# A change to a kernel

A Trainium2 kernel in raw Bass. Each change is traced through the code before it is run; then its result is given, and at the end why.

## The inputs

From the reference program:

~~~python
D_MODEL = 1024
BATCH = 1
SEQ = 256
DEPTH = 4
N_MIXERS = 3
N_A = (DEPTH + 2) // 3
N_B = (DEPTH + 1) // 3
N_C = DEPTH // 3
N_HEADS = 16
HEAD_DIM = D_MODEL // N_HEADS
D_FF = ((8 * D_MODEL // 3 + 127) // 128) * 128
ROPE_THETA = 500000.0
ROT_DIM = HEAD_DIM // 4
Q_BLOCK = 128
EPS = 1e-6
NEG = -1e30
MOBA_BLOCK = 256
MOBA_TOPK = 3
MOBA_Q_CHUNK = 32
MLA_Q_RANK = 384
MLA_KV_RANK = 256
MLA_NOPE = 64
MLA_ROPE = 32
MLA_V = 64
MLA_IN = MLA_Q_RANK + MLA_KV_RANK + MLA_ROPE
DEPTH_2 = 2
H_A = 4
DH_A = 64
W_A = H_A * 2 * DH_A
ROPE_THETA_2 = 10000.0
H_B = 8
N_B_2 = 64
W_B = H_B * N_B_2
R_W = 64
R_A = 64
R_G = 160
RWKV_LN_EPS = 64e-5
H_C = 4
DK_C = 128
DV_C = 128
W_C = H_C * DK_C
HGRN_CHUNK = 32
D_FF_2 = 2816
N_MOD = 9
P_A = 3 * W_A
P_B = 3 * W_B + R_W + R_A + R_G
P_C = 4 * W_C
P_G = 3 * D_MODEL
P_TOTAL = P_A + P_B + P_C + P_G
_drawn_inputs = setup_inputs
def setup_inputs(seed=0):
    out = dict(first_inputs(seed))
    for name, value in second_inputs(seed + 1).items():
        if name != "x":
            out[name + "_2"] = value
    return out
def setup_inputs(seed=0):
    import zlib
    import numpy as np
    out = dict(_drawn_inputs(seed))
    spreads = {}
    factors = {'norm_ffn1': 3.247,
     'norm_ffn2': 3.848,
     'mla_q_norm': 8.0,
     'mla_kv_norm': 8.0,
     'final_norm': 2.759,
     'norm_w_2': 6.021,
     'qk_norm_w_2': 22.105,
     'lambda_qk_2': 5.908,
     'subln_w_2': 200.0,
     'rwkv_w2_2': 4.087,
     'rwkv_a0_2': 8.0,
     'rwkv_k_k_2': 200.0,
     'rwkv_k_a_2': 4.399,
     'rwkv_ln_w_2': 200.0,
     'rwkv_ln_b_2': 200.0,
     'hgrn_lower_bounds_2': 8.0,
     'hgrn_norm_w_2': 37.126}
    for name, (base, spread) in spreads.items():
        noise = np.random.default_rng([zlib.crc32(name.encode()), seed]).standard_normal(out[name].shape)
        drawn = base * np.exp(spread * noise) if base else spread * noise
        out[name] = __import__('jax').numpy.asarray(drawn.astype(out[name].dtype))
    for name, factor in factors.items():
        out[name] = (out[name] * factor).astype(out[name].dtype)
    return out
~~~

## The kernel

This version passes the check below. Parts that the changes do not touch are left out, as marked.

~~~python
import math
from contextlib import ExitStack
import numpy as np
import concourse.bass as bass
from concourse import mybir
F32 = mybir.dt.float32
F32R = mybir.dt.float32r
I32 = mybir.dt.int32
ALU = mybir.AluOpType
ACT = mybir.ActivationFunctionType
AX = mybir.AxisListType
P = 128
D = 1024
KC = D // P
SEQ = 256
NT = SEQ // P
# ... lines 17 to 44 left out
BC = W_B // P
# ... lines 46 to 49 left out
VEC_2 = {}
# ... lines 51 to 54 left out
    VEC_2[_name] = _row
# ... lines 56 to 68 left out
    def half(self, per, add=0):
# ... lines 70 to 83 left out
    def at(self, layer, name, k=0):
        return self.sem, layer * len(self.order) + self.first[name] + k
    def next(self, name):
        assert self.order[self.raised % len(self.order)] == name, (name, self.raised)
        self.raised += 1
        return self.sem, 1
# ... lines 90 to 93 left out
        self.even = 0
# ... lines 95 to 103 left out
        self.lin = 0
# ... lines 105 to 133 left out
def program(nc, A, out):
    ctx = ExitStack()
    with ctx:
# ... lines 137 to 140 left out
        bank = [ctx.enter_context(nc.psum_tensor(f"bank{i}", [P, 512], F32)) for i in range(8)]
        proj_ps = bank[0:2]
        turn_ps = bank[2]
        down_ps = bank[3:7]
        aux_ps = bank[7]
# ... lines 146 to 152 left out
        oT = [o_all[:, i * BC:(i + 1) * BC, :] for i in range(2)]
# ... lines 154 to 208 left out
        vec = sb("vec", [P, 5, P])
# ... lines 210 to 252 left out
        modrow = sb("modrow", [P, 3, D])
# ... lines 254 to 275 left out
        headsum = sb("headsum", [P, P])
# ... lines 277 to 286 left out
        rw_r, rw_k, rw_v_, rw_a = (view(BC, SEQ) for _ in range(4))
        rw_kk, rw_p, rw_t0, rw_t1, rw_t2 = (view(BC, SEQ) for _ in range(5))
        rw_xwa, rw_xg1, rw_xg2 = view(SEQ), view(SEQ), view(SEQ)
# ... lines 290 to 338 left out
        ev_even, ev_odd = sem("ev_even"), sem("ev_odd")
# ... lines 340 to 350 left out
        ln_ev = sem("ln_ev")
# ... lines 352 to 367 left out
        rw_v = Events(sem("rwkv_vector"), ("kk_sq", 1), ("rk", 1), ("expo", 1), ("scaled", 1),
                      ("mats", 16), ("xt", 4), ("x", 4 * LV), ("un0", 1), ("state_c", 1), ("un1", 1),
                      ("ln_ss", 1), ("ln", 1), ("out", 1))
        rw_pe = Events(sem("rwkv_tensor"), ("lora", 1), ("kk_ss", 1), ("vtok", 1), ("bonus", 1), ("kb_turn", 1),
# ... lines 372 to 375 left out
        inv_copied = Events(sem("inverse_copied"), ("copy", 4 * (LV - 1)))
        rw_act = Events(sem("rwkv_scalar"), ("lora_in", 1), ("lora_out", 1), ("kk_norm", 1), ("vtok_c", 1),
# ... lines 378 to 418 left out
        def _(pool):
# ... lines 420 to 535 left out
            for l in range(DEPTH_2):
# ... lines 537 to 547 left out
                for s in range(4 * LV):
# ... lines 549 to 551 left out
                    else:
                        pool.wait_ge(*rw_v.at(l, "mats", 8 * (u // 2) + 7))
# ... lines 554 to 556 left out
                pool.wait_ge(*rw_v.at(l, "ln_ss"))
# ... lines 558 to 562 left out
        def _(sp):
# ... lines 564 to 638 left out
            def linear(w, blocks):
                kc = w.shape[0] // P
                for lo, width in blocks:
                    st = Step(n.load)
                    room(st)
                    dst = wproj[st.odd][:, 0:kc * width].rearrange("p (c n) -> p c n", c=kc)
                    src = w.rearrange("(c p) n -> p c n", p=P)
                    mid = kc // 2
                    for a, b in ((0, mid), (mid, kc)):
                        sp.dma_start(dst[:, a:b], src[:, a:b, lo:lo + width]).then_inc(w_in[st.odd], DMA)
                    n.load += 1
# ... lines 650 to 672 left out
            def small_loads():
# ... lines 674 to 678 left out
                for l in range(DEPTH_2):
                    whole = 14 * P
                    row(1 + l, VEC_2["mu"], A["rwkv_mu_2"][l, 0:whole])
                    sp.dma_start(vec_row[VEC_2["mu"] + 14:VEC_2["mu"] + 15, 1 + l, 0:P_B - whole],
                                  A["rwkv_mu_2"][l:l + 1, whole:P_B]).then_inc(rest_in, DMA)
                    for name in ("w0", "a0", "k_k", "k_a", "ln_w", "ln_b"):
                        row(1 + l, VEC_2[name], A[f"rwkv_{name}_2"][l])
                    row(1 + l, VEC_2["r_k"], A["rwkv_r_k_2"][l].rearrange("h n -> (h n)"))
                    row(1 + l, VEC_2["subln"], A["subln_w_2"][l])
                    row(1 + l, VEC_2["hnorm"], A["hgrn_norm_w_2"][l])
                    for k in range(DEPTH_2):
                        row(1 + l, VEC_2[f"bound{k}"], A["hgrn_lower_bounds_2"][k])
                    row(1 + l, VEC_2["norm_w"], A["norm_w_2"][l].rearrange("a b -> (a b)"))
# ... lines 692 to 700 left out
            for l in range(DEPTH):
# ... lines 702 to 704 left out
                if l % 3 == 0:
                    more_heads(A["sb_w_qkv"][l // 3])
                    linear(A["sb_w_o"][l // 3], WO_BLOCKS)
                elif l % 3 == 1:
                    more_heads(A["moba_w_qkv"][l // 3])
                    linear(A["moba_w_o"][l // 3], WO_BLOCKS)
                else:
                    linear(A["mla_w_in"][l // 3], MLA_BLOCKS)
                    heads_mla(A["mla_w_uq"][l // 3], A["mla_w_ukv"][l // 3])
                    linear(A["mla_w_o"][l // 3], WO_BLOCKS)
                ffn(*gate_up_1("ffn2_w_gate_up", l), A["ffn2_w_down"][l], True,
                    gate_up_1("ffn1_w_gate_up", l + 1) if l < DEPTH - 1 else gate_up_2(0, 0))
            for l in range(DEPTH_2):
                ffn(*gate_up_2(l, 0), A["ffn_w_down_2"][l, 0], False)
# ... lines 719 to 725 stand in the diff
                        gate_block(l, 4 * i + 2 * h, w, P_A + P_B + P_C + i * D + lo)
                        gate_block(l, 4 * i + 2 * h + 1, A[name][l], lo)
                for h, (lo, width) in enumerate(WO_BLOCKS):
                    gate_block(l, 12 + h, A["w_out_2"][l], lo)
                ffn(*gate_up_2(l, 1), A["ffn_w_down_2"][l, 1], True, gate_up_2(l + 1, 0) if l < DEPTH_2 - 1 else None)
        @block.tensor
        def _(pe):
            n = Counts()
            def turn(kc, at_col=0):
                for g in range((kc + 1) // 2):
                    if g % 2 == 0:
                        ps, done, copied, k = turn_ps, tr_even, ev_even, n.even
                        n.even += 1
                    else:
                        ps, done, copied, k = aux_ps, tr_odd, ev_odd, n.odd
# ... lines 741 to 743 left out
                    for c in range(2 * g, min(2 * g + 2, kc)):
                        for t in range(NT):
                            at = ((c - 2 * g) * NT + t) * P
                            cols = slice(at_col + c * P, at_col + (c + 1) * P)
                            last = nc.tensor.transpose(ps[:, at:at + P], tok[:, t, cols], ident[:, :])
                    last.then_inc(done, 1)
            def turned():
                pe.wait_ge(ev_even, n.even)
                if n.odd:
                    pe.wait_ge(ev_odd, n.odd)
            def turn_x(t, scaled):
# ... lines 755 to 757 left out
                elif n.hidden == 0:
# ... lines 759 to 762 left out
                for h in range(2):
                    for c in range(BC):
                        cols = slice((BC * h + c) * P, (BC * h + c + 1) * P)
                        last = nc.tensor.transpose(down_ps[2 * t + h][:, c * P:(c + 1) * P], src[:, t, cols],
# ... lines 767 to 890 left out
            def linear(src, kc, blocks, mid=None):
                turned()
                for lo, width in blocks:
                    w = Step(n.load)
                    rhs = wproj[w.odd][:, 0:kc * width].rearrange("p (c n) -> p c n", c=kc)
                    for t in range(NT):
                        if n.lin:
                            pe.wait_ge(ln_ev, 2 * n.lin - 1 + t)
                        project(w, t, src, rhs, kc, mid=mid if t == NT - 1 and (lo, width) == blocks[-1] else None)
                    n.loaded(1, 2)
                    n.lin += 1
            mod_ps = down_ps[3][:, 384:384 + MOD_COLS]
            def attend(kind, mid=None):
# ... lines 904 to 954 left out
                def turn_pair(i):
# ... lines 956 to 961 left out
                    if heads_cat:
                        for hd in range(2):
                            ps = (turn_ps, down_ps[2])[hd]
# ... lines 965 to 1145 left out
            def project_f(blocks, banks=proj_ps, free=False):
                for b, (lo, width) in enumerate(blocks):
                    w = Step(n.load)
                    slot = wproj[w.odd][:, 0:KC * width].rearrange("p (c n) -> p c n", c=KC)
                    for half in range(2):
                        if half == 0:
                            pe.wait_ge(w_in[w.odd], n.dmas(w, 2))
                        if not free:
                            pe.wait_ge(ln_ev, 2 * n.lin - 1 + half)
                        for q in range(2 * half, 2 * half + 2):
                            m = min(P, width - q * P)
                            if m <= 0:
                                continue
                            for c in range(KC):
                                last = nc.tensor.matmul(
                                    banks[half][0:m, (q % 2) * SEQ:(q % 2 + 1) * SEQ],
                                    slot[:, c, q * P:q * P + m], xT[:, c, :], start=(c == 0), stop=(c == KC - 1))
                        last.then_inc(proj_done, 1)
                    n.loaded(1, 2)
                    n.lin += 1
            def mod_sums(ps, columns=range(MOD_COLS)):
                if columns[0] == 0:
                    pe.wait_ge(mod_added, n.mod + 1)
                for j in columns:
                    last = nc.tensor.matmul(ps[:, j:j + 1], mod_acc[j // 2][:, j % 2 * P:(j % 2 + 1) * P], ones[:, 0:1],
# ... lines 1171 to 1174 left out
                elif columns[0] == 0:
                    last.then_inc(mod_begun, 1)
            def mod_row(l, k, half):
# ... lines 1178 to 1180 left out
                for c in range(BC):
                    at = (3 * k + 2) * KC + BC * half + c
                    last = nc.tensor.matmul(aux_ps[:, c * P:(c + 1) * P], modcol[:, l, at:at + 1].broadcast_to([P, P]),
                                            ident[:, :], start=True, stop=True)
                last.then_inc(rows_made, 1)
                n.rows += 1
            def token_rows(t, ps):
                w = Step(n.load)
                project(w, t, xT, wproj[w.odd][:, :].rearrange("p (c n) -> p c n", c=KC), KC, ps=ps)
                if t == NT - 1:
# ... lines 1191 to 1201 stand in the diff
                for c in range(BC):
                    dst, cols, g_ps = lora(c)
                    nc.tensor.matmul(down_ps[c // 2][:, dst], lora_w[0:64, 0, cols], rw_xwa[0:64], start=True,
                                     stop=True)
                    nc.tensor.matmul(down_ps[2 + c // 2][:, dst], lora_w[64:128, 0, cols], rw_xwa[64:128],
                                     start=True, stop=True)
                for c in range(BC):
                    dst, cols, g_ps = lora(c)
                    nc.tensor.matmul(g_ps[:, dst], lora_w[:, 1, cols], rw_xg1[:], start=(c % 2 == 0), stop=False,
                                     skip_group_check=True)
                for c in range(BC):
                    dst, cols, g_ps = lora(c)
# ... lines 1214 to 1222 stand in the diff
                def from_state(ps, c, which, start):
                    return nc.tensor.matmul(ps[:, c * P:(c + 1) * P], kr_in[:, c, which, :], state[:, c, :],
                                            start=start and c == 0, stop=not start, skip_group_check=True)
                def of_heads(ps, t, kind, by, start, stop, heads=range(8)):
                    for q in heads:
                        cols = slice(q * N_B, (q + 1) * N_B)
                        last = nc.tensor.matmul(ps[:, cols], mats(t, q)[:, kind], by[:, cols], start=start and q == 0, stop=stop,
                                                skip_group_check=True)
                    return last
                def inverse_times(t):
                    for q in range(8):
                        cols = slice(q * N_B, (q + 1) * N_B)
# ... lines 1235 to 1254 stand in the diff
                pe.wait_ge(*rw_v.at(l, "scaled"))
                for c in range(BC):
                    nc.tensor.transpose(down_ps[2][:, c * P:(c + 1) * P], k_end[:, c, :], ident[:, :])
                    last = nc.tensor.transpose(down_ps[3][:, c * P:(c + 1) * P], b_end[:, c, :], ident[:, :])
                last.then_inc(*rw_pe.next("kb_turn"))
                pe.wait_ge(*rw_act.at(l, "kb_c"))
                for k in range(16):
                    t, q = divmod(k, 8)
                    if k >= 4:
                        pe.wait_ge(*rw_v.at(l, "mats", k - 4))
                    c, base = q // 2, 64 * (q % 2)
                    ps = down_ps[q % 4][:, :].rearrange("p (a b n) -> p a b n", a=2, b=2)
                    rows = slice(base, base + 64)
                    for a, sources in enumerate(((kh, k1), (bh, b1))):
                        for blk, src in enumerate(sources):
                            lo = t * P + blk * BLK
                            last = nc.tensor.matmul(ps[:, a, :, blk * BLK:(blk + 1) * BLK],
                                                    src[rows, c, t * P:(t + 1) * P],
                                                    kr_all[rows, c, :, lo:lo + BLK], start=True, stop=True)
                    last.then_inc(*rw_pe.next("mat"))
                pe.wait_ge(*rw_v.at(l, "mats", 7))
                of_heads(turn_ps, 0, 0, v_tok[:, 0], True, True).then_inc(*rw_pe.next("w0"))
                token_rows(1, aux_ps)
                y_ps = (proj_ps[0], proj_ps[1], turn_ps, aux_ps)
                for u in range(4):
                    pe.wait_ge(*rw_v.at(l, "xt", u))
                    if u == 2:
                        pe.wait_ge(*rw_act.at(l, "wc0"))
                    if u == 3:
                        pe.wait_ge(ln_ev, 2 * n.lin)
                    for q in range(4):
                        last = nc.tensor.transpose(y_ps[u][:, q * P:(q + 1) * P], invT[u][:, q, :], ident[:, :])
                    last.then_inc(*rw_pe.next("x0"))
                def product_with_inverse(s):
                    i, u = divmod(s, 4)
                    if i:
                        pe.wait_ge(*inv_copied.at(l, "copy", s - 4))
                    else:
                        pe.wait_ge(*rw_act.at(l, "x0c", u))
# ... lines 1294 to 1298 left out
                def corrections(s):
                    i, u = divmod(s, 4)
                    pe.wait_ge(*rw_act.at(l, "yc", s))
                    if s >= 2:
                        pe.wait_ge(*rw_v.at(l, "x", s - 2))
# ... lines 1304 to 1307 left out
                def turn_inverse(s):
                    pe.wait_ge(*rw_v.at(l, "x", s))
                    if s >= 2:
                        pe.wait_ge(*inv_copied.at(l, "copy", s - 2))
# ... lines 1312 to 1323 left out
                pe.wait_ge(*rw_v.at(l, "x", 4 * (LV - 1) + 1))
                inverse_times(0)
                of_heads(turn_ps, 1, 0, v_tok[:, 1], True, False)
                pe.wait_ge(*rw_v.at(l, "un0"))
# ... lines 1328 to 1333 left out
                last.then_inc(*rw_pe.next("state"))
                of_heads(proj_ps[0], 0, 1, v_tok[:, 0], True, False)
                of_heads(proj_ps[0], 0, 3, u_neg, False, True, range(4))
                pe.wait_ge(*rw_v.at(l, "state_c"))
                for c in range(BC):
                    last = from_state(turn_ps, c, 0, False)
                last.then_inc(*rw_pe.next("w1"))
                of_heads(proj_ps[0], 0, 3, u_neg, False, True, range(4, 8)).then_inc(*rw_pe.next("o0"))
                for c in range(BC):
                    from_state(proj_ps[1], c, 1, True)
                pe.wait_ge(*rw_v.at(l, "x", 4 * (LV - 1) + 3))
                pe.wait_ge(*rw_act.at(l, "wc1"))
                inverse_times(1)
                of_heads(proj_ps[1], 1, 1, v_tok[:, 1], False, False)
                pe.wait_ge(*rw_v.at(l, "un1"))
                of_heads(proj_ps[1], 1, 3, u_neg, False, True).then_inc(*rw_pe.next("o1"))
            def split_linear(l, b, x, w_x, kc, mid=None):
# ... lines 1351 to 1368 left out
                pe.wait_ge(ln_ev, 2 * n.lin - 1)
# ... lines 1370 to 1372 left out
                pe.wait_ge(ln_ev, 2 * n.lin)
# ... lines 1374 to 1380 left out
            def hgrn(l):
                def values(i):
                    pe.wait_ge(*hg_acc.at(l, "acc", i))
                    if i == 0:
                        pe.wait_ge(ln_ev, 2 * n.lin)
# ... lines 1386 to 1399 left out
                for t in range(NT):
                    pe.wait_ge(*rw_act.at(l, f"oc{t}"))
# ... lines 1402 to 1409 left out
                pe.wait_ge(*rw_v.at(l, "ln"))
# ... lines 1411 to 1418 left out
                for i in range(n_lv):
# ... lines 1420 to 1423 left out
                    banks = down_ps[2:4] if i % 2 == 0 else down_ps[0:2]
# ... lines 1425 to 1488 left out
        def _(act):
# ... lines 1490 to 1506 left out
            def round_columns(f, w, src=None, parts=range(2)):
                src = wproj[w.odd] if src is None else src
                for half in parts:
                    act.wait_ge(f_in[f.odd][half], f.half(2 * DMA, 2 * DMA))
                    cols = slice(half * BC * 512, (half + 1) * BC * 512)
                    nc.scalar.copy(rounded(wproj_hi[w.odd][:, cols]), src[:, cols]).then_inc(cols_hi, 1)
            def round_pair(i, w, parts=range(2)):
                for half in parts:
                    act.wait_ge(pair_in[w.odd][half], i.half(3 * DMA, 3 * DMA))
                    cols = pair_half(half)
                    nc.scalar.copy(rounded(wproj_hi[w.odd][:, cols]), wproj[w.odd][:, cols]).then_inc(pair_hi, 1)
            def round_rows(f):
                act.wait_ge(d_in[f.odd], f.half(DMA, DMA))
                nc.scalar.copy(rounded(wdown_hi[f.odd][:]), wdown[f.odd][:]).then_inc(rows_rounded, 1)
# ... lines 1521 to 1534 left out
            def ffn(scaled, lead, ffn_next, final=False, besides={}, pairs_next=False):
                def step(k, st, w):
# ... lines 1537 to 1555 left out
                    nc.scalar.copy(rounded(actT_hi[st.odd][:, :]), turn_ps[:, :]).then_inc(ff_copied, 1)
# ... lines 1557 to 1581 left out
            def attend(kind):
                def evac(i, w, t):
# ... lines 1584 to 1587 left out
                    width = 448 if kind == "mla" else 384
# ... lines 1589 to 1591 left out
                    else:
                        nc.scalar.copy(pair_qkv(kind, i, n.pair)[:, t, 0:width],
                                       proj_ps[t][:, 0:width]).then_inc(at_ev, 1)
# ... lines 1595 to 1604 left out
                def softplus_tails(i, u):
# ... lines 1606 to 1613 left out
                    for hd in range(2):
                        nc.scalar.activation(soft[:, hd], soft[:, hd], ACT.Ln, bias=1.0).then_inc(sb_soft, 1)
                def weights(i, hd):
# ... lines 1617 to 1619 left out
                    for t in range(NT):
                        last = nc.scalar.activation(score[:, hd, t], score[:, hd, t], ACT.Exp,
                                                    bias=negmax[:, hd, t:t + 1],
# ... lines 1623 to 1627 left out
                def copy_pt(i, hd):
# ... lines 1629 to 1631 left out
                    nc.scalar.copy(probT[:, hd, :], down_ps[2 + hd][:, 0:384]).then_inc(at_ptc, 1)
                def copy_outputs(i, c):
                    act.wait_ge(ot_turned, i.n(1, 1))
                    nc.scalar.copy(o_all[:, bass.ds(c.n(), 1), :].rearrange("p c s -> p (c s)"),
                                   aux_ps[:, SEQ:2 * SEQ]).then_inc(ot_copied, 1)
# ... lines 1637 to 1695 left out
            def skip_linear(blocks):
                n.load += len(blocks)
                n.lin += len(blocks)
# ... lines 1699 to 1701 left out
            def mla():
                for b, (lo, width) in enumerate(MLA_BLOCKS):
                    for t in range(NT):
                        act.wait_ge(proj_done, 2 * n.load + 1 + t)
                        nc.scalar.activation(mla_c[:, t, lo:lo + width], proj_ps[t][:, 0:width], ACT.Copy,
                                             scale=rstd[:, t:t + 1]).then_inc(ln_ev, 1)
# ... lines 1708 to 1714 left out
                    n.lin += 1
                n.rstd += 1
                copy_odd(5, lambda c: mla_gains[:, c:c + 1])
                attend("mla")
                out_proj(KC)
            def keep(dst, banks, halves):
                for half in halves:
                    act.wait_ge(proj_done, 2 * n.load + 1 + half)
                    nc.scalar.copy(dst[:, half * 512:(half + 1) * 512], banks[half][:, :]).then_inc(ln_ev, 1)
                if halves[-1] == 1:
# ... lines 1725 to 1731 stand in the diff
                            m = min(P, width - (2 * half + q) * P)
                            at = 4 * b + 2 * half + q
                            last = nc.scalar.activation(dst[0:m], proj_ps[half][0:m, q * SEQ:(q + 1) * SEQ],
                                                        ACT.Copy, scale=one_less[0:m, at:at + 1])
# ... lines 1736 to 1768 stand in the diff
                nc.scalar.activation(kr_all[:, :, 1], rw_p, ACT.Exp)
                nc.scalar.activation(kh, rw_p, ACT.Exp, scale=-1.0)
                nc.scalar.activation(k1, k1, ACT.Exp)
                nc.scalar.activation(kr_in, kr_in, ACT.Exp)
                nc.scalar.activation(k_end, k_end, ACT.Exp).then_inc(*rw_act.next("exps"))
                keep(f_raw, (turn_ps, aux_ps), range(2))
                keep(g_raw, (down_ps[0], aux_ps), range(1))
                act.wait_ge(*rw_pe.at(l, "kb_turn"))
                nc.scalar.copy(kb_tok[:, 0], down_ps[2][:, :])
                nc.scalar.copy(kb_tok[:, 1], down_ps[3][:, :]).then_inc(*rw_act.next("kb_c"))
                act.wait_ge(*rw_pe.at(l, "w0"))
                nc.scalar.copy(w_tok, turn_ps[:, :]).then_inc(*rw_act.next("wc0"))
                keep(g_raw, (down_ps[0], aux_ps), range(1, 2))
                y_ps = (proj_ps[0], proj_ps[1], turn_ps, aux_ps)
                for u in range(4):
                    act.wait_ge(*rw_pe.at(l, "x0", u))
                    nc.scalar.copy(inv[u].rearrange("p q n -> p (q n)"), y_ps[u][:, :]).then_inc(*rw_act.next("x0c"))
                for s in range(4 * LV):
                    if 3 <= s < 4 * (LV - 1) + 3:
                        act.wait_ge(*inv_turned.at(l, "turn", s - 3))
                        nc.scalar.copy(inv[(s - 3) % 4].rearrange("p q n -> p (q n)"),
                                       down_ps[2 + (s - 3) % 2][:, :]).then_inc(*inv_copied.next("copy"))
                    act.wait_ge(*rw_y.at(l, "y", s))
                    nc.scalar.copy(y_sb[s % 4].rearrange("p q n -> p (q n)"),
                                   y_ps[s % 4][:, :]).then_inc(*rw_act.next("yc"))
                act.wait_ge(*rw_pe.at(l, "w1"))
                nc.scalar.copy(w_tok, turn_ps[:, :]).then_inc(*rw_act.next("wc1"))
                for t in range(NT):
                    act.wait_ge(*rw_pe.at(l, f"o{t}"))
                    nc.scalar.copy(tok[:, t, 0:W_B], proj_ps[t][:, :]).then_inc(*rw_act.next(f"oc{t}"))
            def round_block(l, b, halves=range(2)):
# ... lines 1800 to 1803 left out
                for half in halves:
                    which, count = hybrid_landed(l, b)
                    act.wait_ge(hy_in[which][half], count)
                    chunks = slice(half * kc // 2, (half + 1) * kc // 2)
                    src = raw_and_lo(b, st.odd)[0][:, 0:kc * 512].rearrange("p (c n) -> p c n", c=kc)
                    nc.scalar.copy(rounded(block_hi(b)[:, chunks, :]), src[:, chunks, :]).then_inc(hy_hi, 1)
            def hgrn(l):
# ... lines 1811 to 1815 left out
                nc.scalar.activation(h_t, h_t, ACT.Ln, bias=1.0).then_inc(*hg_ln.next("ln"))
# ... lines 1817 to 1820 left out
                if l > 0:
# ... lines 1822 to 1824 left out
                    nc.scalar.activation(h_t, h_t, ACT.Ln, bias=1.0).then_inc(*hb_ln.next("ln"))
                for i, m in enumerate(LEVELS + [P]):
# ... lines 1827 to 1832 left out
                    if i == 0:
                        act.drain()
                        for t in range(NT):
                            act.wait_ge(proj_done, 2 * n.load + 1 + t)
                            nc.scalar.copy(first_gate[:, t, :], proj_ps[t][:, :]).then_inc(ln_ev, 1)
                        copy_odd(BC, lambda c: vec[:, 1 + l, w + c:w + c + 1],
                                 lambda c: vec[:, 1 + l, b_at + c:b_at + c + 1], oT[1])
                    if i == 1:
                        for half in range(2):
                            chunks = slice(half * BC, (half + 1) * BC)
                            nc.scalar.copy(rounded(xg_hi[:, chunks, :]), xT[:, chunks, :]).then_inc(*parts_hi.next("x"))
                    if i == 2:
                        nc.scalar.copy(rounded(o_hi[0][:]), oT[0][:]).then_inc(*parts_hi.next("o0"))
                    if i == 3:
                        act.wait_ge(*rw_v.at(l, "out"))
                        nc.scalar.copy(rounded(o_hi[1][:]), oT[1][:]).then_inc(*parts_hi.next("o1"))
# ... lines 1849 to 1854 left out
                nc.scalar.activation(first_gate, first_gate, ACT.Sigmoid).then_inc(first_gate_ready, 1)
            def hybrid(l):
# ... lines 1857 to 1860 left out
                for b in range(0, 12, 2):
                    for t in range(NT if b else 0):
                        if t == 0:
                            act.wait_ge(ln_ev, 2 * (n.lin + b))
                        act.wait_ge(proj_done, 2 * (n.load + b) + 1 + t)
                        nc.scalar.activation(gate[:, t, :], proj_ps[t][:, :], ACT.Sigmoid).then_inc(ln_ev, 1)
                    if b == 2:
                        at = VEC_2["hnorm"]
                        for g, (ps, done, seen) in enumerate(((turn_ps, tr_even, n.even), (aux_ps, tr_odd, n.odd))):
                            act.wait_ge(done, seen + 1)
                            nc.scalar.activation(rounded(o_hi[2][:, 2 * g:2 * g + 2, :]),
                                                 ps[:, :].rearrange("p (c s) -> p c s", c=2), ACT.Copy,
                                                 scale=vec[:, 1 + l, at:at + 1]).then_inc(*parts_hi.next("o2"))
# ... lines 1874 to 1879 left out
                for g in range(4):
                    ps, done, seen = ((turn_ps, tr_even, n.even), (aux_ps, tr_odd, n.odd))[g % 2]
                    act.wait_ge(done, seen + 1 + g // 2)
                    nc.scalar.copy(rounded(xg_hi[:, 2 * g:2 * g + 2, :]),
                                   ps[:, :].rearrange("p (c s) -> p c s", c=2)).then_inc(*parts_hi.next("y"))
# ... lines 1885 to 1902 left out
            def conditioning():
                act.wait_ge(vec_ready, 1)
                nc.scalar.activation(cond[:, :], vec[:, 0, VEC_1["c"]:VEC_1["c"] + KC], ACT.Silu).then_inc(cond_ready, 1)
# ... lines 1906 to 1908 left out
            def constants():
# ... lines 1910 to 1914 left out
                nc.scalar.activation(lows[:, 3], lows[:, 3], ACT.Ln, bias=1.0).then_inc(low_s, 1)
# ... lines 1916 to 1956 left out
        def _(v):
# ... lines 1958 to 1976 left out
            def take_x(t, gain, hi_parts=None, rest=True):
                scale, bias = gain
# ... lines 1979 to 2023 left out
            def copy_even(kc, gain=None, bias=None, dst=xT):
                for g in range(0, (kc + 1) // 2, 2):
                    v.wait_ge(tr_even, n.even + 1)
# ... lines 2027 to 2034 left out
                    last.then_inc(ev_even, 1)
# ... lines 2036 to 2251 left out
            def add_linear(blocks, then, gated=False):
                for lo, width in blocks:
                    for t in range(NT):
                        v.wait_ge(proj_done, 2 * n.load + 1 + t)
                        piece = hid[:, t, lo:lo + width]
                        if gated:
                            V.tensor_tensor(tok[:, t, lo:lo + width], proj_ps[t][:, 0:width],
                                            modrow[:, 1, lo:lo + width], ALU.mult).then_inc(ln_ev, 1)
                            v.drain()
                            V.tensor_tensor(piece, piece, tok[:, t, lo:lo + width], ALU.add)
                        else:
                            V.tensor_tensor(piece, piece, proj_ps[t][:, 0:width], ALU.add).then_inc(ln_ev, 1)
# ... lines 2264 to 2302 left out
            def mod_take(ps, a, b):
                at = n.mod * MOD_COLS
                V.tensor_copy(modcol[:].rearrange("p a b -> p (a b)")[:, at + a:at + b],
                              ps[:, a:b]).then_inc(mod_taken, 1)
            def mod_columns(l):
                V.tensor_tensor(modcol[:, l], modcol[:, l], vec[:, 3 + l, 0:MOD_ROWS], ALU.add)
# ... lines 2309 to 2312 left out
                w = vec[:, 1 + l, VEC_2["norm_w"]:VEC_2["norm_w"] + 3 * KC].rearrange("p (a b) -> p a b", a=3)
                return V.scalar_tensor_tensor(modA[:, l], cols[:, :, KC:2 * KC], 1.0, w, ALU.add, ALU.mult)
            def take_row(k, half):
                n.rows += 1
                v.wait_ge(rows_made, n.rows)
                V.tensor_copy(modrow[:, k, half * 512:(half + 1) * 512], aux_ps[:, :]).then_inc(rows_taken, 1)
            def layer_scalars(l):
                mu, ka, sub = VEC_2["mu"], VEC_2["k_a"], VEC_2["subln"]
                V.tensor_scalar(one_less[:, 0:15], vec[:, 1 + l, mu:mu + 15], -1.0, 1.0, ALU.mult, ALU.add)
                V.tensor_scalar(one_less[:, 15:19], vec[:, 1 + l, ka:ka + BC], -1.0, 1.0, ALU.mult, ALU.add)
                V.tensor_scalar(vec[:, 1 + l, sub:sub + 1], vec[:, 1 + l, sub:sub + 1], 1.0 - lam_init(l), None,
# ... lines 2324 to 2334 left out
                        V.tensor_scalar(hf[:, c], hf[:, c], lows[:, 4, c:c + 1], None, ALU.add)
                        V.tensor_scalar(hk[:, c], hk[:, c], lows[:, 2, c:c + 1], None, ALU.mult)
                    v.drain()
                    V.tensor_scalar(h_t, hf, -1.0, None, ALU.mult)
                    v.drain()
                    V.tensor_tensor(h_t, h_t, hf, ALU.max).then_inc(*hb_abs.next("abs"))
            def rwkv(l):
# ... lines 2342 to 2348 stand in the diff
                        for q, dst in shift_places(b, half):
                            m = min(P, width - (2 * half + q) * P)
                            mu = scalars("mu", 4 * b + 2 * half + q)
                            last = V.scalar_tensor_tensor(dst[0:m, 1:SEQ], proj_ps[half][0:m, q * SEQ:(q + 1) * SEQ - 1],
                                                          mu[0:m], dst[0:m, 1:SEQ], ALU.mult, ALU.add)
# ... lines 2354 to 2374 stand in the diff
                v.drain()
                V.tensor_tensor(rw_k, rw_k, rw_t2, ALU.mult)
                V.tensor_tensor(rw_a, rw_a, rw_kk, ALU.mult)
                v.drain()
                for c in range(BC):
                    last = V.scalar_tensor_tensor(rw_t0[:, c], rw_r[:, c], scalars("r_k", c), rw_k[:, c],
                                                  ALU.mult, ALU.mult)
                last.then_inc(*rw_v.next("rk"))
                V.tensor_scalar(rw_t1, rw_t1, -math.exp(-0.5), None, ALU.mult)
                v.drain()
                for c in range(BC):
                    V.tensor_tensor_scan(rw_p[:, c], restart[:, :], rw_t1[:, c], 0.0, ALU.mult, ALU.add)
                v.drain()
                V.tensor_tensor(kr_all[:, :, 0], rw_p, rw_t1, ALU.subtract)
# ... lines 2389 to 2402 left out
                V.tensor_tensor(kr_in[:, :, 1, BLK:P], rw_p[:, :, P + BLK:SEQ], first, ALU.add)\
                    .then_inc(*rw_v.next("expo"))
                v.wait_ge(*rw_pe.at(l, "bonus"))
# ... lines 2406 to 2408 left out
                v.wait_ge(*rw_act.at(l, "exps"))
                V.tensor_tensor(kr_all[:, :, 0], kr_all[:, :, 0], rw_kk, ALU.mult)
                V.tensor_tensor(kr_all[:, :, 1], kr_all[:, :, 1], rw_r, ALU.mult)
                V.tensor_tensor(kr_in[:, :, 0], kr_in[:, :, 0], rw_kk[:, :, P:SEQ], ALU.mult)
                V.tensor_tensor(kr_in[:, :, 1], kr_in[:, :, 1], rw_r[:, :, P:SEQ], ALU.mult)
                V.tensor_tensor(bh, kh, rw_a, ALU.mult)
                V.tensor_tensor(b1, k1, rw_a, ALU.mult)
# ... lines 2416 to 2421 left out
                v.sem_inc(*rw_v.next("scaled"))
                q_n = "p q n -> p (q n)"
                for k in range(16):
                    t, q = divmod(k, 8)
                    v.wait_ge(*rw_pe.at(l, "mat", k))
                    V.tensor_tensor(mats(t, q).rearrange(q_n), down_ps[q % 4][:, :],
                                    prod_mask[:].rearrange("p a b n -> p (a b n)"), ALU.mult)\
                        .then_inc(*rw_v.next("mats"))
# ... lines 2430 to 2434 left out
                for u in range(4):
                    V.tensor_tensor(invT[u], ident[:, :].unsqueeze(1).broadcast_to([P, 4, P]), invT[u],
                                    ALU.subtract).then_inc(*rw_v.next("xt"))
                for s in range(4 * LV):
                    v.wait_ge(*rw_z.at(l, "z", s))
                    x = invT[s % 4].rearrange(q_n)
                    V.tensor_tensor(x, x, down_ps[s % 2][:, :], ALU.subtract).then_inc(*rw_v.next("x"))
                for t in range(NT):
                    if t == 1:
                        v.wait_ge(*rw_pe.at(l, "state"))
                        V.tensor_tensor(state, down_ps[0][:, :].rearrange("p (c n) -> p c n", n=P),
                                        headsum[:, :].unsqueeze(1).broadcast_to([P, BC, P]), ALU.mult)\
                            .then_inc(*rw_v.next("state_c"))
                    v.wait_ge(*rw_pe.at(l, f"u{t}"))
                    V.tensor_scalar(u_neg, aux_ps[:, :], -1.0, None, ALU.mult).then_inc(*rw_v.next(f"un{t}"))
                v.wait_ge(ln_ev, 2 * (n.lin + 3))
# ... lines 2451 to 2454 left out
                v.wait_ge(*rw_act.at(l, "oc1"))
# ... lines 2456 to 2465 left out
                V.tensor_reduce(stats[0], sq, AX.X, ALU.add).then_inc(*rw_v.next("ln_ss"))
                decays(l)
                v.wait_ge(*rw_pool.at(l, "ln_rs"))
                V.tensor_tensor(o, o, stats[1].unsqueeze(3).broadcast_to([P, NT, H_B, N_B]), ALU.mult)\
                    .then_inc(*rw_v.next("ln"))
            def finish_rwkv(l):
                def scalars(name, c):
                    at = VEC_2[name] + c
                    return vec[:, 1 + l, at:at + 1]
# ... lines 2475 to 2481 left out
                V.tensor_tensor(oT[1][:], oT[1][:], oT[2][:], ALU.mult).then_inc(*rw_v.next("out"))
# ... lines 2483 to 2492 left out
            def hgrn(l):
# ... lines 2494 to 2504 left out
                def take(i):
                    v.wait_ge(*hg_s.at(l, "s", i))
                    banks = down_ps[0:2] if i % 2 == 0 else down_ps[2:4]
# ... lines 2508 to 2537 left out
                V.tensor_tensor(rounded(o_lo[0][:]), oT[0][:], o_hi[0][:], ALU.subtract).then_inc(*parts_lo.next("o0"))
# ... lines 2539 to 2553 left out
            def finish_hgrn(l):
# ... lines 2555 to 2562 left out
                V.tensor_tensor(rounded(o_lo[1][:]), oT[1][:], o_hi[1][:], ALU.subtract).then_inc(*parts_lo.next("o1"))
            def last_outputs(l):
# ... lines 2565 to 2571 left out
                v.sem_inc(ev_even, 1)
# ... lines 2573 to 2575 left out
            def hybrid(l, then):
# ... lines 2577 to 2579 left out
                for i in range(3):
                    for h, (lo, width) in enumerate(WO_BLOCKS):
# ... lines 2582 to 2584 left out
                        for t in range(NT):
                            if t == 0 and b == 0:
                                v.wait_ge(first_gate_ready, l + 1)
                            elif t == 0:
                                v.wait_ge(ln_ev, 2 * n.lin)
                            if t == 0 and b == 2:
                                v.wait_ge(tr_even, n.even + 1)
# ... lines 2592 to 2594 left out
                            if i == 0:
                                V.tensor_tensor(sum_at, proj_ps[t][:, :], (gate if b else first_gate)[:, t, :],
                                                ALU.mult).then_inc(ln_ev, 1)
                            else:
                                V.tensor_tensor(gate[:, t, :], proj_ps[t][:, :], gate[:, t, :], ALU.mult)
                                v.drain()
                                V.tensor_tensor(sum_at, sum_at, gate[:, t, :], ALU.add).then_inc(ln_ev, 1)
# ... lines 2602 to 2613 left out
                for g in range(4):
                    if g == 2:
                        rest_of_block(l, 12)
                    ps, copied = ((turn_ps, ev_even), (aux_ps, ev_odd))[g % 2]
# ... lines 2618 to 2627 left out
            V.tensor_copy(vec[:, 0, 0:VEC_1_ROWS], turn_ps[:, 0:VEC_1_ROWS]).then_inc(vec_ready, 1)
# ... lines 2629 to 2735 left out
                enter_ffn(1, modulated(l, 2), True)
                ffn(l < DEPTH_2 - 1, (lambda: enter_ffn(0, modulated(l + 1, 0), True)) if l < DEPTH_2 - 1 else nothing,
                    2, {0: (2, 0), 1: (2, 1)})
def lam_init(layer):
    return 0.8 - 0.6 * math.exp(-0.3 * layer)
ARENA = 20224
PAIR_COLS = KC * 384
# ... lines 2743 to 2748 stand in the diff
OTHER_GATES_AT = 5120
MLA_BLOCKS = [(0, 512), (512, MLA_IN - 512)]
CONST_DMAS = 5
VEC_DMAS = 3 + 4
REST_DMAS = DEPTH_2 * 15
SMALL_DMAS = 4
MOD_PARTS = 2 * DEPTH
# ... lines 2756 to 2775 left out
def shape_constants():
    def frequencies(theta, width):
        return np.float32(theta) ** (-np.arange(0, width, 2, dtype=np.float32) / np.float32(width))
# ... lines 2779 to 2796 left out
~~~

## The check

Each version is built for the chip and then run in the instruction-level simulator with its race detector on. The run must end, and the outputs must be finite and agree with the reference within bounds. A version can fail by a data race, a semaphore race, a deadlock, NaN or inf, wrong values, a read of memory that it has not written, or a refusal by the build. The simulator fills memory that was never written with NaN and refuses most reads of bytes that still belong to an earlier tile.

## Change 1, to the kernel above

~~~diff
--- before.py
+++ after.py
@@ -719,7 +719,7 @@
                 w = A["w_in_2"][l]
                 heads(w[:, 0:P_A], H_A)
                 linear(w, HGRN_BLOCKS[:1])
-                linear(w, RWKV_BLOCKS)
+                linear(w, [RWKV_BLOCKS[b] for b in RWKV_ORDER])
                 linear(w, HGRN_BLOCKS[2:3] + HGRN_BLOCKS[1:2] + HGRN_BLOCKS[3:])
                 for i, name in enumerate(("w_out_a_2", "w_out_b_2", "w_out_c_2")):
                     for h, (lo, width) in enumerate(WO_BLOCKS):
@@ -1191,11 +1191,14 @@
                     n.loaded(1, 2)
                     n.lin += 1
             def rwkv(l):
-                project_f(RWKV_BLOCKS[:1])
+                def block_of(i):
+                    return [RWKV_BLOCKS[RWKV_ORDER[i]]]
+                project_f(block_of(0))
                 pe.wait_ge(at_o, n.pair)
                 turn(BC)
-                project_f(RWKV_BLOCKS[1:])
+                project_f(block_of(1))
                 pe.wait_ge(*rw_act.at(l, "lora_in"))
+                pe.wait_ge(ev_even, n.even)
                 pe.wait_ge(small_in, n.small)
                 def lora(c):
                     return slice((c % 2) * SEQ, (c % 2 + 1) * SEQ), slice(c * P, (c + 1) * P), (turn_ps, aux_ps)[c // 2]
@@ -1214,9 +1217,9 @@
                     last = nc.tensor.matmul(g_ps[:, dst], lora_w[0:32, 2, cols], rw_xg2[0:32], start=False,
                                             stop=(c % 2 == 1), skip_group_check=True)
                 last.then_inc(*rw_pe.next("lora"))
-                def head_sums():
+                def head_sums(banks):
                     for half in range(2):
-                        last = nc.tensor.matmul(proj_ps[half][:, :], headsum[:, :],
+                        last = nc.tensor.matmul(banks[half][:, :], headsum[:, :],
                                                 rw_t0[:, 2 * half:2 * half + 2].rearrange("p c s -> p (c s)"),
                                                 start=True, stop=True)
                     return last
@@ -1235,20 +1238,24 @@
                         last = nc.tensor.matmul(aux_ps[:, cols], invT[2 * t + q // 4][:, q % 4], w_tok[:, cols],
                                                 start=True, stop=True)
                     last.then_inc(*rw_pe.next(f"u{t}"))
+                project_f(block_of(2))
                 pe.wait_ge(*rw_v.at(l, "kk_sq"))
-                head_sums().then_inc(*rw_pe.next("kk_ss"))
                 pe.wait_ge(*rw_act.at(l, "lora_out"))
+                head_sums((turn_ps, aux_ps)).then_inc(*rw_pe.next("kk_ss"))
+                project_f(block_of(3))
+                of_v = 2 * n.lin
+                pe.wait_ge(ln_ev, of_v - 1)
+                token_rows(0, proj_ps[0])
+                pe.wait_ge(ln_ev, of_v)
                 for t in range(NT):
                     for c in range(BC):
                         last = nc.tensor.transpose(down_ps[t][:, c * P:(c + 1) * P], rw_v_[:, c, t * P:(t + 1) * P],
                                                    ident[:, :])
                 last.then_inc(*rw_pe.next("vtok"))
-                pe.wait_ge(*rw_act.at(l, "kk_norm"))
-                for t in range(NT):
-                    token_rows(t, proj_ps[t])
+                token_rows(1, proj_ps[1])
                 pe.wait_ge(*rw_v.at(l, "rk"))
                 pe.wait_ge(ln_ev, 2 * n.lin)
-                head_sums().then_inc(*rw_pe.next("bonus"))
+                head_sums(proj_ps).then_inc(*rw_pe.next("bonus"))
                 project_f(HGRN_BLOCKS[1:2], (turn_ps, aux_ps), free=True)
                 pe.wait_ge(*rw_act.at(l, "vtok_c"))
                 token_rows(0, down_ps[0])
@@ -1725,7 +1732,31 @@
                     n.load += 1
                     n.lin += 1
             def rwkv(l):
-                for b, (lo, width) in enumerate(RWKV_BLOCKS):
+                def lora_in():
+                    act.wait_ge(ln_ev, 2 * n.lin)
+                    nc.scalar.activation(rw_xwa[0:64], rw_xwa[0:64], ACT.Tanh)
+                    nc.scalar.activation(rw_xg1[:], rw_xg1[:], ACT.Sigmoid)
+                    nc.scalar.activation(rw_xg2[0:32], rw_xg2[0:32], ACT.Sigmoid).then_inc(*rw_act.next("lora_in"))
+                def lora_out():
+                    act.wait_ge(*rw_pe.at(l, "lora"))
+                    w0, a0 = VEC_2["w0"], VEC_2["a0"]
+                    for c in range(BC):
+                        src = slice((c % 2) * SEQ, (c % 2 + 1) * SEQ)
+                        nc.scalar.activation(rw_t1[:, c], down_ps[c // 2][:, src], ACT.Sigmoid,
+                                             bias=vec[:, 1 + l, w0 + c:w0 + c + 1])
+                        nc.scalar.activation(rw_a[:, c], down_ps[2 + c // 2][:, src], ACT.Sigmoid,
+                                             bias=vec[:, 1 + l, a0 + c:a0 + c + 1])
+                    for half, ps in enumerate((turn_ps, aux_ps)):
+                        last = nc.scalar.copy(oT[2][:, 2 * half:2 * half + 2].rearrange("p c s -> p (c s)"), ps[:, :])
+                    last.then_inc(*rw_act.next("lora_out"))
+                def kk_norm():
+                    act.wait_ge(*rw_pe.at(l, "kk_ss"))
+                    for half, ps in enumerate((turn_ps, aux_ps)):
+                        last = nc.scalar.activation(rw_t2[:, 2 * half:2 * half + 2].rearrange("p c s -> p (c s)"),
+                                                    ps[:, :], ACT.Sqrt)
+                    last.then_inc(*rw_act.next("kk_norm"))
+                for i, b in enumerate(RWKV_ORDER):
+                    width = RWKV_BLOCKS[b][1]
                     for half in range(2):
                         act.wait_ge(proj_done, 2 * n.load + 1 + half)
                         for q, dst in shift_places(b, half):
@@ -1736,33 +1767,20 @@
                         last.then_inc(shift_part, 1)
                     n.load += 1
                     n.lin += 1
-                    if b == 0:
+                    if i == 0:
                         copy_odd(BC, lambda c: vec[:, 1 + l, VEC_2["subln"]:VEC_2["subln"] + 1], None, oT[0])
+                        lora_in()
+                    elif i == 1:
+                        lora_out()
+                    elif i == 2:
+                        kk_norm()
                 act.wait_ge(ln_ev, 2 * n.lin)
-                nc.scalar.activation(rw_xwa[0:64], rw_xwa[0:64], ACT.Tanh)
-                nc.scalar.activation(rw_xg1[:], rw_xg1[:], ACT.Sigmoid)
-                nc.scalar.activation(rw_xg2[0:32], rw_xg2[0:32], ACT.Sigmoid).then_inc(*rw_act.next("lora_in"))
-                act.wait_ge(*rw_pe.at(l, "lora"))
-                w0, a0 = VEC_2["w0"], VEC_2["a0"]
-                for c in range(BC):
-                    src = slice((c % 2) * SEQ, (c % 2 + 1) * SEQ)
-                    nc.scalar.activation(rw_t1[:, c], down_ps[c // 2][:, src], ACT.Sigmoid,
-                                         bias=vec[:, 1 + l, w0 + c:w0 + c + 1])
-                    nc.scalar.activation(rw_a[:, c], down_ps[2 + c // 2][:, src], ACT.Sigmoid,
-                                         bias=vec[:, 1 + l, a0 + c:a0 + c + 1])
-                for half, ps in enumerate((turn_ps, aux_ps)):
-                    last = nc.scalar.copy(oT[2][:, 2 * half:2 * half + 2].rearrange("p c s -> p (c s)"), ps[:, :])
-                last.then_inc(*rw_act.next("lora_out"))
-                act.wait_ge(*rw_pe.at(l, "kk_ss"))
-                for half in range(2):
-                    last = nc.scalar.activation(rw_t2[:, 2 * half:2 * half + 2].rearrange("p c s -> p (c s)"),
-                                                proj_ps[half][:, :], ACT.Sqrt)
-                last.then_inc(*rw_act.next("kk_norm"))
+                keep(modrow[:, 2, :], proj_ps, range(1))
                 act.wait_ge(*rw_pe.at(l, "vtok"))
                 for t in range(NT):
                     last = nc.scalar.copy(v_tok[:, t, :], down_ps[t][:, :])
                 last.then_inc(*rw_act.next("vtok_c"))
-                keep(modrow[:, 2, :], proj_ps, range(2))
+                keep(modrow[:, 2, :], proj_ps, range(1, 2))
                 nc.scalar.preload_act_table_set("natural_log_exp_and_others")
                 act.wait_ge(*rw_v.at(l, "expo"))
                 nc.scalar.activation(kr_all[:, :, 0], kr_all[:, :, 0], ACT.Exp)
@@ -2342,7 +2360,21 @@
                 def scalars(name, c):
                     at = VEC_2[name] + c
                     return vec[:, 1 + l, at:at + 1]
-                for b, (lo, width) in enumerate(RWKV_BLOCKS):
+                def squared_keys():
+                    v.drain()
+                    for c in range(BC):
+                        V.tensor_scalar(rw_kk[:, c], rw_k[:, c], scalars("k_k", c), None, ALU.mult)
+                    v.drain()
+                    V.tensor_tensor(rw_t0, rw_kk, rw_kk, ALU.mult).then_inc(*rw_v.next("kk_sq"))
+                def unit_keys():
+                    v.wait_ge(*rw_act.at(l, "kk_norm"))
+                    V.tensor_scalar(rw_t2, rw_t2, 1e-12, None, ALU.max)
+                    v.drain()
+                    V.reciprocal(rw_t2, rw_t2)
+                    v.drain()
+                    V.tensor_tensor(rw_kk, rw_kk, rw_t2, ALU.mult)
+                for i, b in enumerate(RWKV_ORDER):
+                    width = RWKV_BLOCKS[b][1]
                     for half in range(2):
                         n.shift += 1
                         v.wait_ge(shift_part, n.shift)
@@ -2354,21 +2386,14 @@
                         last.then_inc(ln_ev, 1)
                     n.load += 1
                     n.lin += 1
-                    if b == 0:
+                    if i == 0:
                         copy_even(BC, lambda c: vec[:, 1 + l, VEC_2["subln"]:VEC_2["subln"] + 1], None, oT[0])
+                    elif i == 1:
+                        squared_keys()
+                    elif i == 2:
+                        unit_keys()
                 v.drain()
                 flat = "p c s -> p (c s)"
-                for c in range(BC):
-                    V.tensor_scalar(rw_kk[:, c], rw_k[:, c], scalars("k_k", c), None, ALU.mult)
-                v.drain()
-                V.tensor_tensor(rw_t0, rw_kk, rw_kk, ALU.mult).then_inc(*rw_v.next("kk_sq"))
-                v.wait_ge(*rw_act.at(l, "kk_norm"))
-                V.tensor_scalar(rw_t2, rw_t2, 1e-12, None, ALU.max)
-                v.drain()
-                V.reciprocal(rw_t2, rw_t2)
-                v.drain()
-                V.tensor_tensor(rw_kk, rw_kk, rw_t2, ALU.mult)
-                v.drain()
                 for c in range(BC):
                     V.tensor_scalar(rw_t2[:, c], rw_a[:, c], scalars("k_a", c), one_less[:, 15 + c:16 + c],
                                     ALU.mult, ALU.add)
@@ -2743,6 +2768,7 @@
 CONSTANTS_END = 11712
 WO_BLOCKS = [(0, 512), (512, 512)]
 RWKV_BLOCKS = [(P_A, 512), (P_A + 512, 512), (P_A + 1024, 512), (P_A + 1536, P_B - 1536)]
+RWKV_ORDER = (3, 1, 0, 2)
 HGRN_BLOCKS = [(P_A + P_B + i * 512, 512) for i in range(4)]
 HYB = 14
 GATES_AT = 11776
~~~

### Trace

1. Hunks in order.
   - SP: RWKV weight blocks are loaded in `RWKV_ORDER = (3, 1, 0, 2)`.
   - PE `rwkv`: one block, `turn(BC)`, one block, then the lora matmuls, with a new `ev_even` wait.
   - PE `head_sums(banks)`: the bank becomes an argument.
   - PE: block 2, key sums into `turn_ps, aux_ps`, block 3, `token_rows(0)`, v transposes, `token_rows(1)`, bonus in `proj_ps`. The `kk_norm` wait is dropped.
   - ACT: `lora_in`, `lora_out` and `kk_norm` move inside the block loop, and `keep(modrow...)` is split around `vtok`.
   - DVE: `squared_keys` and `unit_keys` move inside the loop.
   - The constant `RWKV_ORDER` is added.

2. Do weights and consumers agree? P_B = 3*512 + 64 + 64 + 160 = 1824, so block 3 is 288 wide (128 + 128 + 32), feeding xwa, xg1 and xg2. Blocks 1, 0 and 2 are k, r and v. SP loads 3, 1, 0, 2, and `block_of(i)` uses the same tuple for widths. ACT and DVE pass the real `b` to `shift_places(b, half)`, and DVE indexes `mu` by `4 * b + 2 * half + q`. The `one_less` index on ACT is likewise by `b`. All four engines follow one order.

3. Does any `Events.next` assertion break? PE raises lora, kk_ss, vtok, bonus. ACT raises lora_in (i=0), lora_out (i=1), kk_norm (i=2), then vtok_c and exps. DVE raises kk_sq (i=1), then rk. The printed orders for `rw_v` and `rw_pe` match these. The `rw_act` list prints lora_in, lora_out, kk_norm, vtok_c. Counts are unchanged.

4. Is there a cycle? Let L be `n.lin` at entry.
   - PE projects block 3 and turns. ACT shifts block 3, raising `shift_part` twice. DVE adds, bringing `ln_ev` to 2L+2.
   - ACT `copy_odd` needs `tr_odd`, raised by `turn` before the next projection. `lora_in` waits for `ln_ev` 2L+2, which needs only DVE's i=0.
   - PE projects k into the freed banks, then waits for lora_in and `ev_even`. DVE's `copy_even` follows its i=0 adds, so both arrive.
   - PE does lora and then projects r, which needs `ln_ev` 2L+3 and 2L+4 from DVE on k. ACT has shifted k before it enters `lora_out`.
   - PE waits for kk_sq (end of DVE i=1) and lora_out (end of ACT i=1), and raises kk_ss. ACT shifts r, then takes kk_ss. DVE adds r, then waits for kk_norm.
   - PE projects v after `ln_ev` 2L+6, raised before `unit_keys`.

   No arrow points backwards.

5. Are lora's banks free? It writes `down_ps[0:4]`, `turn_ps` and `aux_ps`. DVE reads `turn_ps` in `copy_even`, and the added `pe.wait_ge(ev_even, n.even)` covers that. ACT reads `aux_ps` in `copy_odd`, issued before `lora_in`. The Trainium skill gives ACT as strict FIFO, and the increment sits on the third later activation. For the down banks, `at_o` and the lora_in chain put attention's work on ACT and DVE behind PE.

6. Can the key sums overwrite lora output in `turn_ps` and `aux_ps`? `pe.wait_ge(*rw_act.at(l, "lora_out"))` stands before `head_sums((turn_ps, aux_ps))`, and lora_out is raised on the last copy out of those banks. Closed.

7. With the PE `kk_norm` wait gone, who protects the key sums? The next writer of those banks is `project_f(HGRN_BLOCKS[1:2], (turn_ps, aux_ps), free=True)`, with no `ln_ev` wait. Before it PE waits for rk. DVE raises rk after `unit_keys`, whose first line waits for kk_norm. The bank reads are therefore finished, transitively.

8. `token_rows(0, proj_ps[0])` starts after `ln_ev` reaches of_v-1 = 2L+7, DVE's half 0 of v. That add waited on `shift_part`, so ACT's read of bank 0 is done too. The transposes and `token_rows(1, proj_ps[1])` come after 2L+8, when all of `rw_v_` and bank 1 are settled. Their targets `down_ps[0:2]` were read by lora_out, already waited for.

9. Could ACT's own `ln_ev` increments satisfy PE's wait for 2L+8 early? `keep(..., range(1))` raises `ln_ev`, but ACT first waits for `ln_ev` 2*n.lin = 2L+8. All DVE increments precede it. Likewise `lora_in` waits at 2L+2, while only DVE is raising. No semaphore race.

10. `keep` for half 0 waits `2 * n.load + 1`, posted by `token_rows(0)`. `n.load` and `n.lin` advance only when `halves[-1] == 1`, so the split counts as one block, like the `g_raw` pair. ACT takes `vtok` between them, in PE's order. PE's bonus waits for `ln_ev` 2*n.lin, after `token_rows(1)` has counted the block, so both halves are out of `proj_ps`.

11. DVE hazards. `squared_keys` opens with `v.drain()` after the k adds, then drains between `rw_kk` and `rw_t0`. PE reads `rw_t0` after kk_sq. The next write of `rw_t0` is for rk, after kk_norm, hence after the sums. `unit_keys` drains between its three operations, and its final product is separated from later readers by the kept `v.drain()` after the loop. `rw_a` and `rw_t1` are written by `lora_out`, before kk_norm on ACT, so DVE's wait for kk_norm covers them.

12. ACT's `lora_in` rewrites xwa, xg1 and xg2 in place after DVE's adds are waited for. PE reads them after lora_in. `lora_out` writes `rw_t1`, `rw_a` and `oT[2]`, which the k and r blocks do not touch. The moved bank reads remain legal: ACT reads PSUM, and nothing goes to GpSimd.

13. One doubt stays: the first rwkv write now goes to `rw_xwa`, `rw_xg1` and `rw_xg2` instead of `rw_r`, and can precede PE's `at_o` wait. Does that region hold attention data DVE still uses? The arena offsets and attention scratch are in left-out lines, so this cannot be settled. PE's own attention reads precede the block's `proj_done`.

14. Weighing: no printed line yields a fault. The riskiest new access is the key sums in `turn_ps, aux_ps`. Its entry is closed by the `lora_out` wait and its exit by `unit_keys` waiting for kk_norm before rk. The expectation is a pass, with a possible arena overlap race as the residual risk.

Verdict before the run: it passes the check (chance of passing: 77 in 100).

### Result

The version passed the check. It also gave the right result on a Trainium2 chip.

## Why change 1 passed

A near version failed with a semaphore race:

~~~text
SemaphoreRace: Activation (I-20451) increments semaphore 157:ln_ev from 30 to 31 and is not ordered after PE (I-12242)'s wait for it >= 30, which can be met by DVE (I-24261) (incremented it to 30) and also by this update: on hardware the wait may pass after either.
~~~

From that version to this one:

~~~diff
--- before.py
+++ after.py
@@ -1775,4 +1775,5 @@
                     elif i == 2:
                         kk_norm()
+                act.wait_ge(ln_ev, 2 * n.lin)
                 keep(modrow[:, 2, :], proj_ps, range(1))
                 act.wait_ge(*rw_pe.at(l, "vtok"))
~~~

The easiest place to break is `ln_ev`, a counter that both DVE and ACT raise. With L standing for `n.lin` on entry to `rwkv`, PE sets `of_v = 2 * n.lin` = 2L+8. It issues `token_rows(0, proj_ps[0])` once `ln_ev` reaches 2L+7, then waits for 2L+8, which should mean that DVE has added the second half of the v block.

That first token product raises `proj_done`, which lets ACT run `keep(modrow[:, 2, :], proj_ps, range(1))`, whose copy also raises `ln_ev`. The kept line `act.wait_ge(ln_ev, 2 * n.lin)` holds ACT back until DVE's 2L+8. PE's wait can then be met by DVE only.

The near version lacks exactly that line. Its message shows PE waiting for 30, met either by DVE's increment to 30 or by ACT's 30 to 31. The PE wait is likely `pe.wait_ge(ln_ev, of_v)`, with 30 as 2L+8. If ACT's increment comes first, PE may transpose `rw_v_` and reuse `proj_ps[1]` before DVE's half is done.

The rule is the message's: an increment that could meet a wait meant for another must be ordered after that wait or after the intended value. In the kernel before the change, the same ACT line stood before the Tanh, and `keep` came after `kk_ss` and `vtok`.

The trace in hindsight. Step 9 decided it: it asked whether ACT's own `ln_ev` increments could meet PE's wait for 2L+8, and closed that with ACT's wait for 2L+8, the one line that the near version lacks. Steps 4, 8 and 10 count correctly: 2L+3 and 2L+4 for r, 2L+5 and 2L+6 for v, `of_v` = 2L+8, and the split `keep` counted once. Step 13 rested on left-out arena lines; the clean simulator run reported no race there, and the chip's result was right, though one right result on the chip does not exclude an overlap.

To carry over. When a semaphore raised by two engines gates a third, and a change lets one of them start after only part of the other's work, check that its first increment is ordered after the value the third engine waits for, or after that wait.
